# A change to a kernel

A Trainium2 kernel in raw Bass. Each change is traced through the code before it is run; then its result is given, and at the end why.

## The inputs

From the reference program:

~~~python
D_MODEL = 1024
BATCH = 1
SEQ = 256
DEPTH = 1
N_META = 16
GDN_HEADS = 8
GDN_DK = 128
GDN_DV = 128
CONV_WIDTH = 4
CHUNK = 64
ATT_HEADS = 8
ATT_KV_HEADS = 2
ATT_HD = 128
ATT_GROUP = ATT_HEADS // ATT_KV_HEADS
IDX_HEADS = 8
IDX_HD = 64
TOPK_MAX = 256
Q_BLOCK = 128
ROPE_THETA = 10000.0
D_FF = 4 * D_MODEL
EPS = 1e-6
GDN_QK_W = GDN_HEADS * GDN_DK
GDN_V_W = GDN_HEADS * GDN_DV
ATT_Q_W = ATT_HEADS * ATT_HD
ATT_KV_W = ATT_KV_HEADS * ATT_HD
SPLITS = (GDN_QK_W, GDN_QK_W, GDN_V_W, GDN_V_W, GDN_HEADS, GDN_HEADS,
          ATT_Q_W, ATT_KV_W, ATT_KV_W, IDX_HEADS * IDX_HD, IDX_HD, IDX_HEADS,
          D_MODEL, D_MODEL)
N_IN = sum(SPLITS)
GRID_W = 64
CTX_LEN = 256
N_HEADS = 8
HEAD_DIM = D_MODEL // 16
QK_W = N_HEADS * 2 * HEAD_DIM
V_W = N_HEADS * 2 * HEAD_DIM
ATTN_SCALE = HEAD_DIM ** -0.5
ROT_FREQS = HEAD_DIM // 4
ROPE_BASE = 10000.0
LAMBDA_STD = 0.1
F_GROUPS = 4
F_GROUP_DIM = D_MODEL // 8
F_W = F_GROUPS * F_GROUP_DIM
Q_OFF = 0
K_OFF = Q_OFF + QK_W
def setup_inputs(seed=0):
    out = dict(first_inputs(seed))
    for name, value in second_inputs(seed + 1).items():
        if name != "x":
            out[name + "_2"] = value
    return out
def setup_inputs(seed=0):
    import zlib
    import numpy as np
    out = dict(_drawn_inputs(seed))
    spreads = {}
    factors = {'gdn_norm': 3.819,
     'post_mix_norm': 3.606,
     'pre_mlp_norm': 4.044,
     'post_mlp_norm': 4.626,
     'ctx_2': 3.254,
     'b_mod_2': 4.923,
     'norm1_g_2': 8.0,
     'norm2_g_2': 8.0,
     'lam_q1_2': 64.0,
     'lam_k1_2': 8.0,
     'lam_q2_2': 8.0,
     'lam_k2_2': 7.838,
     'subln_g_2': 44.262,
     'b_router_group_2': 8.0,
     'b_router_expert_2': 25.706,
     'final_g_2': 23.389}
    for name, (base, spread) in spreads.items():
        noise = np.random.default_rng([zlib.crc32(name.encode()), seed]).standard_normal(out[name].shape)
        drawn = base * np.exp(spread * noise) if base else spread * noise
        out[name] = __import__('jax').numpy.asarray(drawn.astype(out[name].dtype))
    for name, factor in factors.items():
        out[name] = (out[name] * factor).astype(out[name].dtype)
    return out
~~~

## The kernel

This version passes the check below. Parts that the changes do not touch are left out, as marked.

~~~python
import math
from contextlib import ExitStack
import concourse.bass as bass
import numpy as np
from concourse import mybir
D = 1024
KT = D // 128
META = 16
SEQ = 256
T = META + SEQ
H = 8
CH = 128
NCH = SEQ // CH
NSYS = H * NCH
LEVELS = 7
META_LEVELS = 4
# ... lines 17 to 27 left out
CAP = 64
# ... lines 29 to 32 left out
MOD_TILES = 6 * D // 128
MOD_UNITS = MOD_TILES // 2
# ... lines 35 to 40 left out
C1, C1_W = _layout([("ident", 128), ("ones", 128), ("eps", 1), ("upper", 128), ("rot_att", 128), ("rot_idx", 128),
# ... lines 42 to 46 left out
SM, SM_W = _layout([("g_pre_mix", KT), ("g_post_mix", KT), ("g_pre_mlp", KT), ("g_post_mlp", KT),
                    ("g_n1", KT), ("g_n2", KT), ("g_final", KT), ("conv", 24 * 4), ("gdn_norm", 1),
                    ("subln", 1), ("b_mod", MOD_TILES), ("c", KT * 2), ("dt_bias", H), ("a_log", H),
                    ("b_router", 20)])
# ... lines 51 to 59 stand in the diff
        order += [("gate_a", u), ("bg", u)]
# ... lines 61 to 75 stand in the diff
ORDER = weight_order()
FIRST_EXPERT = ORDER.index(("e_up", 0))
BASE = FIRST_EXPERT // SLOTS
assert len(ORDER) % SLOTS == 0 and FIRST_EXPERT % SLOTS == 0
class Steps:
# ... lines 81 to 85 left out
    def settle(self):
        self.eng.wait_ge(self.sem, self.n)
# ... lines 88 to 91 left out
        self.at, self.full_when, self.free_when = {}, {}, {}
# ... lines 93 to 96 left out
        before = self.freed[bank]
# ... lines 98 to 104 left out
        self.full_when[name] = (self.full[bank], self.filled[bank])
        return self.full[bank]
def build(nc, stream, h_in, ctx_in, c1_in, c2_in, sm_in, ws_in, wr_in, lam_in, out):
    f32 = mybir.dt.float32
    ALU, ACT, AX = mybir.AluOpType, mybir.ActivationFunctionType, mybir.AxisListType.X
    mul, add, sub = ALU.mult, ALU.add, ALU.subtract
    top = ExitStack()
    with top:
        def sb(stack, name, *shape):
            return stack.enter_context(nc.sbuf_tensor(name, list(shape), f32))
        def sem(name):
            return top.enter_context(nc.semaphore(name))
        ring = sb(top, "ring", 128, SLOTS, KT * UNIT_COLS)
        c1 = sb(top, "c1", 128, C1_W)
        sm = sb(top, "sm", 128, SM_W)
        hT = sb(top, "hT", 128, KT, SEQ)
        modT = sb(top, "modT", 128, MOD_TILES, 2)
        silu_c = sb(top, "silu_c", 128, KT, 2)
        a1 = sb(top, "a1", 128, KT, 2)
        a2 = sb(top, "a2", 128, KT)
        rB = sb(top, "rB", 128, T)
        root = sb(top, "root", 128, T)
# ... lines 127 to 131 left out
        def small(name):
            a, w = SM[name]
            return sm[:, a:a + w]
        ident, ones, upper, eps = cst("ident"), cst("ones"), cst("upper"), cst("eps")
        with ExitStack() as mixer:
# ... lines 137 to 139 left out
            with ExitStack() as m:
# ... lines 141 to 148 left out
                low = sb(m, "low", 128, NSYS, 128)
                masked = sb(m, "masked", 128, 2, 512)
                prod = sb(m, "prod", 128, 2, 512)
                state = sb(m, "state", 128, 2, H * 128)
                scr = sb(m, "scr", 128, 2, 1024)
                metas = sb(m, "metas", 128, 10, 128)
# ... lines 155 to 157 left out
            with ExitStack() as m:
# ... lines 159 to 177 left out
                y_dsa = sb(m, "y_dsa", 128, H, SEQ)
        with ExitStack() as rest:
# ... lines 180 to 187 left out
            with ExitStack() as m:
# ... lines 189 to 196 left out
                heads = sb(m, "heads", 128, H, SEQ)
# ... lines 198 to 203 left out
            with ExitStack() as m:
# ... lines 205 to 207 left out
                h2tok = sb(m, "h2tok", 128, 2, D)
                rt = sb(m, "rt", 128, 24, 32)
                slot_of = sb(m, "slot_of", 128, 2, 2)
                gate_of = sb(m, "gate_of", 128, 2, 2)
# ... lines 212 to 218 stand in the diff
                ysT = sb(m, "ysT", 128, KT * 128)
# ... lines 220 to 225 left out
        psum = [top.enter_context(nc.psum_tensor(f"bank{b}", [128, 512], f32)) for b in range(8)]
        banks = Banks([sem(f"bank_full{b}") for b in range(8)], [sem(f"bank_free{b}") for b in range(8)])
# ... lines 228 to 234 left out
        act_step, dve_step, out_stored = sem("act_step"), sem("dve_step"), sem("out_stored")
        block = top.enter_context(nc.Block())
        def full(eng, name):
            eng.wait_ge(*banks.full_when[name])
# ... lines 239 to 241 left out
        def emptied(eng, name, but=0):
            eng.wait_ge(banks.free[banks.at[name]], banks.free_when[name] - but)
        sq_ready = sem("sq_ready")
        silu_ready = sem("silu_ready")
# ... lines 246 to 256 left out
        masked_ready = sem("masked_ready")
# ... lines 258 to 283 left out
        xg_full = [sem(f"xg_full{j}") for j in range(2)]
        xg_ready = [sem(f"xg_ready{j}") for j in range(2)]
# ... lines 286 to 293 left out
        LEVEL_ITEMS = [(l, g) for l in range(LEVELS) for g in (4, 0, 1, 2, 3) if g < 4 or l < META_LEVELS]
# ... lines 295 to 318 left out
        ATT = [(qt, h) for qt in range(2) for h in range(H)]
# ... lines 320 to 332 left out
        def _(pe):
# ... lines 334 to 342 left out
            def take(name, drains=1, bank=None):
                b, before = banks.take(name, drains, bank)
                if before:
                    pe.wait_ge(banks.free[b], before)
                return psum[b]
            def done(name, ins):
                ins.then_inc(banks.fill(name), 1)
            def group(dst, pairs):
                for i, (lhs, rhs) in enumerate(pairs):
                    last = nc.tensor.matmul(dst, lhs, rhs, start=(i == 0), stop=(i == len(pairs) - 1))
                return last
# ... lines 354 to 368 left out
            def mod_unit(u):
                tiles_of_unit("mod", u, silu_c, 2, [("mod", u)])
            def feature_sum(name, src, n, drains=1):
                dst = take(name, drains)
                done(name, group(dst[:, 0:n], [(ones, src[:, k, :]) for k in range(KT)]))
# ... lines 374 to 382 stand in the diff
            dst = take("gba", 2)
            for g, a in enumerate((0, META, META + CH)):
                last = group(dst[:, g * 16:(g + 1) * 16], [(nT[:, k, a:a + 128], gba[:, k, :]) for k in range(KT)])
# ... lines 386 to 389 left out
            for i in range(12):
                n = T if i < 8 else 512
# ... lines 392 to 399 stand in the diff
                last = nc.tensor.matmul(dst[:, ci * 8:(ci + 1) * 8], upper, tok[:, 3, (1 + ci) * 8:(2 + ci) * 8], start=True, stop=True)
# ... lines 401 to 426 left out
            def level_p(n):
                l, g = LEVEL_ITEMS[n]
                pe.wait_ge(masked_ready, n + 1)
# ... lines 430 to 436 left out
            def level_q(n):
# ... lines 438 to 449 left out
                done(("QT", n), last)
            for n in range(len(LEVEL_ITEMS)):
# ... lines 452 to 461 stand in the diff
            emptied(pe, ("QT", LEVEL_ITEMS.index((META_LEVELS - 1, 4))))
            done("meta_v", nc.tensor.matmul(dst[:, 0:128], metas[:, 9, :], metas[:, 7, :], start=True, stop=True))
# ... lines 464 to 555 left out
            def att_logits(n):
                qt, h = ATT[n]
                dst = take(("lg", n))
                done(("lg", n), nc.tensor.matmul(dst[:, 0:nkeys(qt)], aq[:, h, qt * 128:(qt + 1) * 128],
                                                 ak[:, h // 4, 0:nkeys(qt)], start=True, stop=True))
# ... lines 561 to 567 left out
            def att_values(n):
                qt, h = ATT[n]
                emptied(pe, ("pt", n))
                dst = take(("ao", n), 1)
# ... lines 572 to 584 stand in the diff
                    emptied(pe, ("ao", len(ATT) - 1))
                tiles_of_unit("bd", u, y_dsa, SEQ, [("bd", u)])
# ... lines 587 to 598 stand in the diff
            pe.wait_ge(sq_ready, 17)
            feature_sum("ss_ctx", sq, CTX)
            pe.wait_ge(up_ready, 16)
            for cp in range(4):
                dst = take(("down", cp))
                for kg in range(4):
                    s, cnt = unit("down", cp * 4 + kg)
                    for j in range(2):
                        for k in range(KT):
                            last = nc.tensor.matmul(dst[:, j * SEQ:(j + 1) * SEQ], by_k(s)[:, k, j * 128:(j + 1) * 128],
                                                    up[:, kg * KT + k, :], start=(kg == 0 and j == 0 and k == 0),
# ... lines 610 to 624 stand in the diff
                tiles_of_unit("q2", u, lat, SEQ, [("q2", u)])
# ... lines 626 to 648 left out
            def scores2(n):
                qt, h = ATT[n]
                for i in range(2):
                    dst = take(("s2", n, i), 2)
                    done(("s2", n, i), nc.tensor.matmul(dst[:, :], q2[64 * i:64 * i + 64, h, qt * 128:(qt + 1) * 128],
                                                        k2[64 * i:64 * i + 64, h, :], start=True, stop=True))
            def transpose2(n):
                pe.wait_ge(prob_ready, len(ATT) + n + 1)
# ... lines 657 to 660 left out
            def values2(n):
                qt, h = ATT[n]
                emptied(pe, ("at2", n))
                dst = take(("o2", n))
                done(("o2", n), group(dst[:, 0:128], [(v2[:, i, h * 128:(h + 1) * 128], aT[:, n % 2, i * 128:(i + 1) * 128]) for i in range(4)]))
# ... lines 666 to 672 left out
            def dft_tokens(g):
                emptied(pe, ("z", g))
                dst = take(("four", g))
# ... lines 676 to 692 stand in the diff
                done(("hss", j), nc.tensor.matmul(dst[:, :], ones, sq1[:, 2 * j:2 * j + 2, :], start=True, stop=True))
            def four_out(u):
# ... lines 695 to 703 left out
                else:
                    done(("fo", u), last)
            four_slot = [None]
# ... lines 707 to 712 stand in the diff
                tiles_of_unit("gate2f", u, lat, SEQ, [("gate2f", u)])
                if u % 2 == 0:
                    four_slot[0] = unit("fo", u // 2)
                four_out(u)
            pe.wait_ge(merged2_ready, 4)
            for u in range(4):
# ... lines 719 to 724 stand in the diff
            for qt in range(2):
                last = group(dst[:, qt * 20:(qt + 1) * 20], [(h2[:, k, qt * 128:(qt + 1) * 128], wr[:, k, :]) for k in range(KT)])
# ... lines 727 to 738 left out
            done("rank", group(dst[:, 32:48], [(ones, m0), (ones, m1)]))
            for b in range(8):
                pe.wait_ge(banks.free[b], banks.freed[b])
# ... lines 742 to 763 stand in the diff
                        for t in range(2):
                            a = (2 * q + t) * CAP
                            last = group(psum[2 + j][:, a:a + CAP], [(w[:, k, t * 128:(t + 1) * 128], x[:, k, :]) for k in range(KT)])
# ... lines 767 to 781 left out
                for ft in range(KT):
                    if ft % 4 == 0:
                        pe.wait_ge(ysT_ready, 2 * n + (1 + ft // 4))
# ... lines 785 to 793 left out
        def _(sp):
            sp.dma_start(qc[:, :, :], h_in).then_inc(h_loaded, 16)
            sp.dma_start(sm[:, :], sm_in).then_inc(sm_loaded, 16)
            sp.dma_start(c1[:, :], c1_in).then_inc(c1_loaded, 16)
# ... lines 798 to 823 left out
        def _(pool):
            pool.dma_start(ws[:, :], ws_in).then_inc(ws_loaded, 16)
# ... lines 826 to 831 stand in the diff
        @block.scalar
        def _(act):
            step = Steps(act, act_step)
            A = nc.scalar.activation
            def evac(name, dst, width, scale=1.0):
                src = full(act, name)[0:dst.shape[0], 0:width]
                if len(dst.shape) == 3:
                    src = src.rearrange("p (a b) -> p a b", b=dst.shape[2])
                A(dst, src, ACT.Copy, scale=scale).then_inc(free(name), 1)
            def evac_mod(u):
                evac(("mod", u), modT[:, 2 * u:2 * u + 2, :], 4)
            def rms_root(name, n, dst, width=D):
                A(dst, full(act, name)[:, 0:n], ACT.Sqrt, bias=eps, scale=1.0 / width).then_inc(free(name), 1)
            act.wait_ge(sm_loaded, 16)
            A(a1[:, :, :], small("c").rearrange("p (k n) -> p k n", n=2), ACT.Sigmoid).then_inc(sig_ready, 1)
            act.wait_ge(h_loaded, 16)
# ... lines 848 to 855 stand in the diff
            for t in range(24):
                kind, j = CONV_TILES[t]
                emptied(act, (kind, j))
                if t >= 2:
                    act.wait_ge(silu_ready, t)
                A(scr[:, t % 2, 0:T], conv_dst(t), ACT.Sigmoid).then_inc(sig_ready, 1)
            act.wait_ge(silu_ready, 25)
            for i in range(13):
                if i < 12:
# ... lines 865 to 867 left out
                    if i >= 2:
                        act.wait_ge(*banks.full_when[("l2", i - 2)])
                    A(dst if i < 8 else dst.rearrange("p (a b) -> p a b", b=SEQ), src, ACT.Square).then_inc(sq_ready, 1)
                if i >= 1:
                    j = i - 1
                    n = T if j < 8 else 512
# ... lines 874 to 881 stand in the diff
            step.settle()
# ... lines 883 to 885 left out
            A(metas[:, 4, :], metas[:, 4, :], ACT.Exp).then_inc(meta_exp_ready, 1)
            for h in range(H + 1):
                if h < H:
                    act.wait_ge(decay_arg_ready, h + 1)
                    A(scr[:, h % 2, 256:512], full(act, ("GB", h))[:, 0:256], ACT.Exp).then_inc(free(("GB", h)), 1)
# ... lines 891 to 901 left out
            for n, (l, g) in enumerate(LEVEL_ITEMS):
# ... lines 903 to 912 stand in the diff
            for ci in range(NCH):
                for hg in range(2):
                    evac(("vn", ci, hg), scr[:, hg, 512:1024], 512)
                for hg in range(2):
                    evac(("o", ci, hg), y_gdn[:, hg * 4:hg * 4 + 4, ci * 128:(ci + 1) * 128], 512)
            for u in range(4):
                A(inv[:, 4 * u:4 * u + 4, :], full(act, ("gz", u))[:, :].rearrange("p (a b) -> p a b", b=128), ACT.Sigmoid).then_inc(sig_ready, 1)
                act.wait_ge(sig_ready, 26 + u)
                A(k_tail[:, 4 * u:4 * u + 4, :], full(act, ("gz", u))[:, :].rearrange("p (a b) -> p a b", b=128), ACT.Copy).then_inc(free(("gz", u)), 1)
            emptied(act, ("o", NCH - 1, 1))
            A(low[:, :, :], y_gdn[:, :, :].rearrange("p h (c s) -> p (h c) s", s=128), ACT.Square).then_inc(sq_ready, 1)
# ... lines 924 to 940 left out
            for u in range(4):
# ... lines 942 to 948 stand in the diff
                    if n >= 2:
# ... lines 950 to 957 stand in the diff
                        act.wait_ge(*banks.full_when[("ao", k - 2)])
# ... lines 959 to 967 stand in the diff
                A(gate[:, u % 2, :], full(act, ("gate_b", u))[:, :], ACT.Sigmoid).then_inc(free(("gate_b", u)), 1)
            for u in range(4):
                bank = full(act, ("wo", u))[:, :].rearrange("p (a b) -> p a b", b=SEQ)
                ins = A(sq[:, 2 * u:2 * u + 2, :], bank, ACT.Square)
# ... lines 972 to 983 stand in the diff
            act.wait_ge(nM_ready, 1)
            A(sq[:, :, :], ctxT[:, :, :], ACT.Square).then_inc(sq_ready, 1)
            rms_root("ss_ctx", CTX, root[:, 0:CTX])
            for cp in range(4):
                bank = full(act, ("down", cp))[:, :].rearrange("p (a b) -> p a b", b=SEQ)
                ins = A(sq[:, 2 * cp:2 * cp + 2, :], bank, ACT.Square)
# ... lines 990 to 1003 stand in the diff
                evac(("k2", 2 * u), k2[:, 2 * u, :], 512)
                evac(("k2", 2 * u + 1), k2[:, 2 * u + 1, :], 512)
            for u in range(4):
                for tp in range(2):
# ... lines 1008 to 1014 stand in the diff
                        act.wait_ge(*banks.full_when[("at2", n - 2)])
# ... lines 1016 to 1033 stand in the diff
                rms_root(("hss", j), 512, q2[:, 2 * j:2 * j + 2, :].rearrange("p a b -> p (a b)"), 128)
            for u in range(4):
# ... lines 1036 to 1045 stand in the diff
            A(rflat(180, 2), rflat(180, 2), ACT.Exp).then_inc(rexp_ready, 1)
            for qt in range(2):
                for i in range(2):
                    evac(("ht", qt, i), h2tok[:, qt, i * 512:(i + 1) * 512], 512)
            def expert_pass(pair, n):
                act.wait_ge(spread_full, n + 1)
# ... lines 1052 to 1058 stand in the diff
                for j in range(2):
                    act.wait_ge((unit_used, unit_used2)[j][5], n + ((BASE + 1) if j == 0 else 1))
                    A(ys[:, :, j * CAP:(j + 1) * CAP], psum[j][:, :].rearrange("p (a b) -> p a b", b=CAP), ACT.Copy).then_inc(ys_ready, 1)
                for i in range(2):
                    act.wait_ge(ysT_full, 2 * n + (1 + i))
                    A(ysT[:, i * 512:(i + 1) * 512], psum[2 + i][:, :], ACT.Copy).then_inc(ysT_ready, 1)
# ... lines 1065 to 1069 left out
        def _(dve):
            step = Steps(dve, dve_step)
            TT, TS, STT, CP = nc.vector.tensor_tensor, nc.vector.tensor_scalar, nc.vector.scalar_tensor_tensor, nc.vector.tensor_copy
            def split(ap, b):
                return ap.rearrange("p (a b) -> p a b", b=b)
            def over(ap, n):
                return ap.unsqueeze(1).to_broadcast([ap.shape[0], n, ap.shape[1]])
            def each(ap, n):
                return ap.unsqueeze(2).to_broadcast([ap.shape[0], ap.shape[1], n])
# ... lines 1079 to 1091 left out
            TT(silu_c[:, :, :], small("c").rearrange("p (k n) -> p k n", n=2), a1[:, :, :], mul).then_inc(silu_ready, 1)
# ... lines 1093 to 1096 left out
            TT(tok[:, 1, :].rearrange("p (g n) -> p g n", n=8), bank[:, 0:48].rearrange("p (g n) -> p g n", n=16)[:, :, 8:16],
               over(small("dt_bias"), 3), add).then_inc(free("gba"), 1)
# ... lines 1099 to 1102 left out
            def silu(t):
                dve.wait_ge(sig_ready, t + 2)
                TT(conv_dst(t), conv_dst(t), scr[:, t % 2, 0:T], mul).then_inc(silu_ready, 1)
# ... lines 1106 to 1121 left out
            for i in range(12):
# ... lines 1123 to 1129 left out
                else:
                    q = qc[:, 2 * (i - 8):2 * (i - 8) + 2, META:T]
                    STT(q, q, 128.0 ** -0.5, split(r, SEQ), mul, mul).then_inc(normed_ready, 1)
# ... lines 1133 to 1145 left out
            CP(split(metas[:, 3, :], META), vc[:, :, 0:META]).then_inc(tri_ready, 1)
            emptied(dve, "gct", 1)
            TS(tok[:, 6, 0:16], psum[banks.at["gct"]][:, 0:16], -1.0, None, mul).then_inc(free("gct"), 1)
# ... lines 1149 to 1154 left out
            TS(metas[:, 4, :], bank[:, 0:128], mcol[:, 0:1], 0.0, sub, ALU.min).then_inc(meta_arg_ready, 1)
# ... lines 1156 to 1162 left out
            TT(metas[:, 5, :], metas[:, 5, :], bank[:, 128:256], mul).then_inc(free("metaGB"), 1)
            step(TS(metas[:, 6, :], kbank[:, 128:256], mcol[:, 2:3], None, mul))
            TS(metas[:, 7, :], kbank[:, 256:384], mcol[:, 1:2], None, mul).then_inc(free("metaK"), 1)
# ... lines 1166 to 1176 left out
            def decay_use(h):
# ... lines 1178 to 1184 left out
                TT(low[:, 2 * h:2 * h + 2, :], split(bank[:, 0:256], 128), split(dt, 128), mul).then_inc(free(("KQ", h)), 1)
                step(TT(qc[:, h, META:T], qc[:, h, META:T], scr[:, h % 2, 256:512], mul))
                emptied(dve, ("KQ", h))
                TT(low[:, 2 * h:2 * h + 2, :], low[:, 2 * h:2 * h + 2, :], split(full(dve, ("GB", h))[:, 256:512], 128), mul).then_inc(free(("GB", h)), 1)
            for h in range(H + 1):
                if h < H:
                    decay_args(h)
                if h >= 1:
# ... lines 1193 to 1208 stand in the diff
                xt = metas[:, 9:10, :] if g == 4 else invT[:, 4 * g:4 * g + 4, :]
                w = 1 if g == 4 else 4
                if l == 0:
                    emptied(dve, ("P", n))
                    step(TT(x, over(ident, w), split(prod[:, n % 2, 0:w * 128], 128), sub))
                    TT(xt, over(ident, w), split(full(dve, ("QT", n))[:, 0:w * 128], 128), sub).then_inc(free(("QT", n)), 1)
                    return
# ... lines 1216 to 1226 stand in the diff
                    bank = full(dve, ("kS", ci, hg))
# ... lines 1228 to 1259 left out
            for i, (kind, j) in enumerate(ROPES):
# ... lines 1261 to 1267 left out
                TT(split(rot1[:, 0:w * n], n), split(bank[:, 0:w * n], n), over(sin, w), mul).then_inc(free(("rot", i)), 1)
# ... lines 1269 to 1271 left out
                TT(raw, split(rot1[:, 0:w * n], n), split(rot2[:, 0:w * n], n), add).then_inc(roped_ready, 1)
            emptied(dve, "iw")
            for n, (qt, h) in enumerate(ATT):
# ... lines 1275 to 1278 left out
                else:
                    dve.wait_ge(score_ready, n)
                    STT(sc, relu[:, n % 2, 0:nkeys(qt)], iw[:, qt, h:h + 1], sc, mul, add).then_inc(score_ready, 1)
            dve.wait_ge(score_ready, len(ATT))
# ... lines 1283 to 1296 left out
            def merge_a(u):
                emptied(dve, ("gate_a", u))
                TT(merged[:, 2 * u:2 * u + 2, :], split(gate[:, u % 2, :], SEQ), split(full(dve, ("bg", u))[:, :], SEQ), mul).then_inc(free(("bg", u)), 1)
# ... lines 1300 to 1306 left out
            for n in range(len(ATT) + 1):
                if n < len(ATT):
# ... lines 1309 to 1312 left out
                    STT(lmask[:, n % 2, 0:w], full(dve, ("lg", n))[:, 0:w], 128.0 ** -0.5, bias[:, qt, 0:w], mul, add).then_inc(free(("lg", n)), 1)
# ... lines 1314 to 1322 left out
            for u in range(4):
# ... lines 1324 to 1327 left out
                TT(merged[:, 2 * u:2 * u + 2, :], merged[:, 2 * u:2 * u + 2, :], split(gated[:, :], SEQ), add).then_inc(merged_ready, 1)
# ... lines 1329 to 1332 left out
            TT(hT[:, :, :], hT[:, :, :], mix[:, :, :], add).then_inc(h1_ready, 1)
# ... lines 1334 to 1345 left out
            TT(ctxT[:, :, :], ctxT[:, :, :], over(rB[:, 0:CTX], KT), mul).then_inc(h1_ready, 1)
            inv_rms("ss_mlp", SEQ)
            emptied(dve, ("down", 3))
# ... lines 1349 to 1363 stand in the diff
            inv_rms("ss_x", SEQ)
# ... lines 1365 to 1374 left out
            for i in range(8):
# ... lines 1376 to 1379 left out
                TT(split(rot3[:, 0, :], SEQ), split(bank[:, :], SEQ), over(cst2("sin_ax"), 2), mul).then_inc(free(("rot2", i)), 1)
# ... lines 1381 to 1383 left out
                TT(raw, split(rot3[:, 0, :], SEQ), split(rot3[:, 1, :], SEQ), add).then_inc(roped2_ready, 1)
            for n in range(len(ATT) + 1):
                if n < len(ATT):
# ... lines 1387 to 1389 left out
                    dve.wait_ge(banks.free[banks.at[("s2", n, 1)]], banks.free_when[("s2", n, 1)] - 1)
                    TS(st[:, 2:4], st[:, 0:2], 0.125, None, mul).then_inc(nmax_ready, 1)
                if n >= 1:
# ... lines 1393 to 1401 left out
                    STT(esc[:, k % 2, 0, :], esc[:, k % 2, 1, :], st[:, 7:8], esc[:, k % 2, 0, :], mul, add).then_inc(prob_ready, 1)
# ... lines 1403 to 1413 left out
            for u in range(4):
# ... lines 1415 to 1417 left out
                emptied(dve, ("gate2f", u))
                TT(rot3[:, u % 2, :], gate2[:, 1, :], full(dve, ("fo", u))[:, :], mul).then_inc(free(("fo", u)), 1)
# ... lines 1420 to 1425 stand in the diff
                    k = 2 * u + j
                    ins = STT(hT[:, k, :], bank[:, j * SEQ:(j + 1) * SEQ], modT[:, 16 + k, 0:1], hT[:, k, :], mul, add)
# ... lines 1428 to 1433 left out
            for k in range(KT):
                ins = TS(h2[:, k, :], h2[:, k, :], modT[:, 24 + k, 0:1], None, add)
                if k == KT - 1:
# ... lines 1437 to 1442 stand in the diff
            rank = over(rflat(300, 4), 2)
# ... lines 1444 to 1458 left out
            TT(logits, bank[:, 0:40].rearrange("p (q n) -> p q n", n=20), over(small("b_router"), 2), add).then_inc(free("router"), 1)
# ... lines 1460 to 1516 left out
            def expert_pass(pair, n):
# ... lines 1518 to 1533 left out
                for j in range(2):
                    dve.wait_ge(sig_w1_ready[j], n + 1)
                    stp(TT(sg[:, j, :], sg[:, j, :], psum[2 + j][:, 0:4 * CAP], mul))
                    TT(hid[:, j, :, :], split(sg[:, j, :], CAP), split(psum[2 + j][:, 4 * CAP:8 * CAP], CAP), mul).then_inc(hid_ready[j], 1)
# ... lines 1538 to 1682 left out
~~~

## The check

Each version is built for the chip and then run in the instruction-level simulator with its race detector on. The run must end, and the outputs must be finite and agree with the reference within bounds. A version can fail by a data race, a semaphore race, a deadlock, NaN or inf, wrong values, a read of memory that it has not written, or a refusal by the build. The simulator fills memory that was never written with NaN and refuses most reads of bytes that still belong to an earlier tile. The race detector takes semaphore waits and drains, with what follows from them, as order. Queue order serves between TensorE's matmuls and transposes, except in the row-tile case below; on another engine it does not order a compute instruction's write after an earlier compute instruction's read, whatever the distance. It also counts as data races, when nothing orders them, two engines on one PSUM bank and 32-partition quadrant, reads included; two matmuls from different row tiles of one tiling mode into one bank and quadrant; and two Pool instructions in which different Q7 cores both read or both write the same 16 partitions, the cores being counted from each operand's start partition. A wait on an engine's compute instruction covers its earlier compute instructions. Most reads of SBUF or PSUM bytes last written under another tensor's name are refused, padding included.

## Change 1, to the kernel above

~~~diff
--- before.py
+++ after.py
@@ -51,9 +51,8 @@
 C2_AT = C1["upper"][0]
 WS, WS_W = _layout([("gba", KT * 16), ("ik", KT * 128), ("iw", KT * 8)])
 def weight_order():
-    order = [("mod", u) for u in range(4)]
-    order += [("gk", u) for u in range(4)] + [("gv", u) for u in range(4)] + [("gq", u) for u in range(4)]
-    order += [("mod", u) for u in range(4, 16)]
+    order = [("gk", u) for u in range(4)] + [("gv", u) for u in range(4)] + [("gq", u) for u in range(4)]
+    order += [("mod", u) for u in range(6)]
     order += [("gz", u) for u in range(4)] + [("aq", u) for u in range(4)] + [("ak", 0), ("av", 0)]
     order += [("iq", u) for u in range(2)]
     for u in range(4):
@@ -61,15 +60,17 @@
     for u in range(4):
         order += [("gate_b", u), ("bd", u)]
     order += [("wo", u) for u in range(4)]
-    order += [("mod", u) for u in range(16, 20)]
+    order += [("mod", u) for u in range(6, 11)]
     order += [("up", u) for u in range(16)]
     order += [("down", u) for u in range(16)]
-    order += [("mod", u) for u in range(20, 24)]
+    order += [("mod", u) for u in range(11, 16)]
     order += [("q2", u) for u in range(4)] + [("k2", u) for u in range(4)] + [("v2", u) for u in range(4)]
     order += [("f2", u) for u in range(2)]
+    order += [("mod", 16), ("mod", 17)]
     for u in range(4):
-        order += [("gate2a", u), ("ao", u), ("gate2f", u)] + ([("fo", u // 2)] if u % 2 == 0 else [])
+        order += [("gate2a", u)] + ([("mod", 18), ("mod", 19)] if u == 0 else []) + [("ao", u), ("gate2f", u)] + ([("fo", u // 2)] if u % 2 == 0 else [])
     order += [("wo2", u) for u in range(4)]
+    order += [("mod", u) for u in range(20, 24)]
     for e in range(N_EXP):
         order += [("e_up", 4 * e + u) for u in range(4)] + [("e_down", 2 * e + u) for u in range(2)]
     return order
@@ -212,7 +213,7 @@
                 pick = sb(m, "pick", 128, 2, 2 * CAP)
                 pick_gated = sb(m, "pick_gated", 128, 2, 2 * CAP)
                 spread = sb(m, "spread", 128, SEQ)
-                xg = sb(m, "xg", 128, 2, KT * CAP)
+                xg = sb(m, "xg", 128, KT, 2 * CAP)
                 sg = sb(m, "sg", 128, 2, 4 * CAP)
                 hid = sb(m, "hid", 128, 2, 4, CAP)
                 ys = sb(m, "ys", 128, KT, 2 * CAP)
@@ -374,9 +375,6 @@
             pe.wait_ge(c1_loaded, 16)
             pe.wait_ge(sq_ready, 1)
             feature_sum("ss_in", vc[:, :, :], T)
-            pe.wait_ge(silu_ready, 1)
-            for u in range(4):
-                mod_unit(u)
             pe.wait_ge(nT_ready, 1)
             pe.wait_ge(ws_loaded, 16)
             gba = ws[:, 0:KT * 16].rearrange("p (k n) -> p k n", n=16)
@@ -392,8 +390,9 @@
                 pe.wait_ge(sq_ready, 2 + i)
                 dst = take(("l2", i), 1)
                 done(("l2", i), nc.tensor.matmul(dst[:, 0:n], ones, scr[:, i % 2, 0:n], start=True, stop=True))
-                if i % 4 == 3:
-                    mod_unit(4 + i // 4)
+            pe.wait_ge(silu_ready, 1)
+            for u in range(4):
+                mod_unit(u)
             pe.wait_ge(tri_ready, 1)
             dst = take("gct", 2)
             for ci in range(NCH):
@@ -452,10 +451,9 @@
                 level_p(n)
                 if n >= 1:
                     level_q(n - 1)
-                if n % 4 == 3 and 7 + n // 4 < 16:
-                    mod_unit(7 + n // 4)
+            mod_unit(4)
             level_q(len(LEVEL_ITEMS) - 1)
-            mod_unit(15)
+            mod_unit(5)
             assert ORDER[at[0]] == ("gz", 0), ORDER[at[0]]
             pe.wait_ge(scan_ready, 1)
             dst = take("meta_v", 1)
@@ -572,13 +570,14 @@
                 g = h // 4
                 done(("ao", n), group(dst[:, 0:128], [(av[0:m, i, g * 128:(g + 1) * 128], probT[0:m, n % 2, i * 128:(i + 1) * 128])
                                                       for i, (a, m) in enumerate(key_tiles(qt))]))
-            for n in range(len(ATT) + 2):
-                if n < len(ATT):
-                    att_logits(n)
+            att_logits(0)
+            for n in range(len(ATT) + 3):
+                if n + 1 < len(ATT):
+                    att_logits(n + 1)
                 if 1 <= n <= len(ATT):
                     att_transpose(n - 1)
-                if n >= 2:
-                    att_values(n - 2)
+                if n >= 3:
+                    att_values(n - 3)
             for u in range(4):
                 tiles_of_unit("gate_b", u, real, SEQ, [("gate_b", u)])
                 if u == 0:
@@ -587,12 +586,14 @@
             pe.wait_ge(merged_ready, 4)
             for u in range(4):
                 tiles_of_unit("wo", u, merged, SEQ, [("wo", u)])
-            for u in range(16, 20):
-                mod_unit(u)
             pe.wait_ge(sq_ready, 15)
             feature_sum("ss_mix", sq, SEQ)
+            for u in range(6, 9):
+                mod_unit(u)
             pe.wait_ge(sq_ready, 16)
             feature_sum("ss_h1", sq, SEQ)
+            for u in range(9, 11):
+                mod_unit(u)
             pe.wait_ge(nM_ready, 1)
             for u in range(16):
                 tiles_of_unit("up", u, nM, SEQ, [("up", u)])
@@ -610,15 +611,17 @@
                                                     stop=(kg == 3 and k == KT - 1), skip_group_check=True)
                     last.then_inc(unit_used[s], 1)
                 banks.full_when[("down", cp)] = (unit_used[s], cnt)
-            for u in range(20, 24):
-                mod_unit(u)
             pe.wait_ge(lamp_ready, 1)
             dst = take("lam")
             done("lam", nc.tensor.matmul(dst[:, 0:2], ones[0:64, :], lam[0:64, 4:6], start=True, stop=True))
             pe.wait_ge(sq_ready, 18)
             feature_sum("ss_mlp", sq, SEQ)
+            for u in range(11, 14):
+                mod_unit(u)
             pe.wait_ge(sq_ready, 19)
             feature_sum("ss_x", sq1, SEQ)
+            for u in range(14, 16):
+                mod_unit(u)
             pe.wait_ge(hcl_ready, 1)
             lat = hcl[:, :, CTX:CTX + SEQ]
             for u in range(4):
@@ -676,17 +679,20 @@
                 done(("four", g), group(dst[:, 0:SEQ], [(zdft[:, g, nt, p * 128:(p + 1) * 128], dft_n[:, (2 * nt + p) * SEQ:(2 * nt + p + 1) * SEQ])
                                                         for nt in range(2) for p in range(2)]))
             pe.wait_ge(roped2_ready, 8)
-            for n in range(len(ATT) + 2):
-                if n < len(ATT):
-                    scores2(n)
+            scores2(0)
+            for n in range(len(ATT) + 3):
+                if n + 1 < len(ATT):
+                    scores2(n + 1)
+                if n < 2:
+                    mod_unit(16 + n)
                 if 2 <= n < 6:
                     dft_features(n - 2)
                 if 4 <= n < 8:
                     dft_tokens(n - 4)
                 if 1 <= n <= len(ATT):
                     transpose2(n - 1)
-                if n >= 2:
-                    values2(n - 2)
+                if n >= 3:
+                    values2(n - 3)
             pe.wait_ge(sq_ready, 20)
             for j in range(4):
                 dst = take(("hss", j))
@@ -707,6 +713,8 @@
             for u in range(4):
                 tiles_of_unit("gate2a", u, lat, SEQ, [("gate2a", u)])
                 if u == 0:
+                    mod_unit(18)
+                    mod_unit(19)
                     pe.wait_ge(heads_ready, 1)
                     emptied(pe, ("four", 3))
                 tiles_of_unit("ao", u, heads, SEQ, [("ao2", u)])
@@ -719,6 +727,8 @@
                 tiles_of_unit("wo2", u, merged2, SEQ, [("wo2", u)])
             pe.wait_ge(sq_ready, 21)
             feature_sum("ss_x1", sq2, SEQ)
+            for u in range(20, 24):
+                mod_unit(u)
             pe.wait_ge(h2_ready, 1)
             pe.wait_ge(wr_loaded, 16)
             dst = take("router")
@@ -742,22 +752,22 @@
             pe.wait_ge(zeros_ready, 1)
             acc = psum[4:8]
             for b in range(4):
-                nc.tensor.matmul(acc[b][:, :], xg[:, 0, 0:128], xg[:, 1, :], start=True, stop=False, skip_group_check=True)
+                nc.tensor.matmul(acc[b][:, :], xg[:, 0, :], xg[:, 4:8, :], start=True, stop=False, skip_group_check=True)
             def expert_pass(pair, n):
                 loaded = [16 * (pair + (BASE + 1)), 16 * (pair + 1)]
                 pe.wait_ge(pick_ready, n + 1)
                 for qt in range(2):
                     last = nc.tensor.transpose(psum[2][:, qt * 128:(qt + 1) * 128], pick_gated[:, qt, :], ident)
                 last.then_inc(spread_full, 1)
-                for j in range(2):
-                    for ft in range(KT):
-                        last = group(psum[j][:, ft * CAP:(ft + 1) * CAP],
-                                     [(h2tok[:, qt, ft * 128:(ft + 1) * 128], pick[:, qt, j * CAP:(j + 1) * CAP]) for qt in range(2)])
-                    last.then_inc(xg_full[j], 1)
+                for ft in range(KT):
+                    last = group(psum[ft // 4][:, (ft % 4) * 2 * CAP:(ft % 4 + 1) * 2 * CAP],
+                                 [(h2tok[:, qt, ft * 128:(ft + 1) * 128], pick[:, qt, :]) for qt in range(2)])
+                    if ft % 4 == 3:
+                        last.then_inc(xg_full[ft // 4], 1)
                 pe.wait_ge(spread_ready, n + 1)
                 for j in range(2):
-                    pe.wait_ge(xg_ready[j], n + 1)
-                    x = xg[:, j, :].rearrange("p (k c) -> p k c", c=CAP)
+                    pe.wait_ge(xg_ready[1 - j], n + 1)
+                    x = xg[:, :, j * CAP:(j + 1) * CAP]
                     for q in range(4):
                         pe.wait_ge((unit_loaded, unit_loaded2)[j][q], loaded[j])
                         w = (ring, ring2)[j][:, q, :].rearrange("p (k n) -> p k n", n=UNIT_COLS)
@@ -826,6 +836,17 @@
             pool.dma_start(hT[:, :, :], h_in[:, :, META:T]).then_inc(res_loaded, 16)
             pool.dma_start(wr[:, :, :], wr_in).then_inc(wr_loaded, 16)
             pool.dma_start(lam[0:64, 0:4], lam_in).then_inc(lam_loaded, 16)
+            emptied(pool, ("GB", H - 1))
+            for n, (l, g) in enumerate(LEVEL_ITEMS):
+                if n >= 2:
+                    pool.wait_ge(*banks.full_when[("P", n - 2)])
+                a, _w = C1["levels"]
+                m = c1[:, a + 128 * l:a + 128 * (l + 1)]
+                if g == 4:
+                    nc.gpsimd.tensor_tensor(masked[:, n % 2, 0:128], metas[:, 5, :], m, mul).then_inc(masked_ready, 1)
+                else:
+                    nc.gpsimd.tensor_tensor(masked[:, n % 2, :].rearrange("p (a b) -> p a b", b=128), low[:, 4 * g:4 * g + 4, :],
+                                            m.unsqueeze(1).to_broadcast([128, 4, 128]), mul).then_inc(masked_ready, 1)
             pool.wait_ge(merged_ready, 4)
             pool.dma_start(ctxT[:, :, :], ctx_in).then_inc(ctx_loaded, 16)
             pool.dma_start(c2[:, :], c2_in).then_inc(c2_loaded, 16)
@@ -848,8 +869,6 @@
             A(vc[:, :, :], qc[:, :, :], ACT.Square).then_inc(sq_ready, 1)
             act.wait_ge(c1_loaded, 16)
             rms_root("ss_in", T, root[:, :])
-            for u in range(4):
-                evac_mod(u)
             bank = full(act, "gba")
             A(tok[:, 0, :].rearrange("p (g n) -> p g n", n=8), bank[:, 0:48].rearrange("p (g n) -> p g n", n=16)[:, :, 0:8],
               ACT.Sigmoid).then_inc(free("gba"), 1)
@@ -874,8 +893,8 @@
                     if j >= 2:
                         act.wait_ge(normed_ready, j - 1)
                     A(scr[:, j % 2, 512:512 + n], full(act, ("l2", j))[:, 0:n], ACT.Sqrt, bias=eps).then_inc(free(("l2", j)), 1)
-                    if j % 4 == 3:
-                        evac_mod(4 + j // 4)
+            for u in range(4):
+                evac_mod(u)
             act.wait_ge(absx_ready, 1)
             step(A(tok[:, 2, :], tok[:, 2, :], ACT.Exp, scale=-1.0))
             step(A(tok[:, 7, 0:8], small("a_log"), ACT.Exp))
@@ -903,10 +922,12 @@
                 w = 512 if g < 4 else 128
                 if n >= 2:
                     act.wait_ge(*banks.full_when[("QT", n - 2)])
+                    if LEVEL_ITEMS[n - 2][0] == 0:
+                        emptied(act, ("QT", n - 2))
                 evac(("P", n), prod[:, n % 2, 0:w], w)
-                if n % 4 == 3:
-                    evac_mod(7 + n // 4)
-            evac_mod(15)
+                if n == len(LEVEL_ITEMS) - 1:
+                    evac_mod(4)
+            evac_mod(5)
             evac("meta_v", metas[:, 3, :], 128)
             for hg in range(2):
                 evac(("S0", hg), state[:, 0, hg * 512:(hg + 1) * 512], 512)
@@ -942,7 +963,7 @@
                 if u >= 2:
                     emptied(act, ("bg", u - 2))
                 A(gate[:, u % 2, :], full(act, ("gate_a", u))[:, :], ACT.Sigmoid).then_inc(free(("gate_a", u)), 1)
-            for n in range(len(ATT) + 2):
+            for n in range(len(ATT) + 4):
                 if n < len(ATT):
                     qt, h = ATT[n]
                     act.wait_ge(nmax_ready, n + 1)
@@ -950,8 +971,8 @@
                         act.wait_ge(*banks.full_when[("pt", n - 2)])
                     A(prob[:, n % 2, 0:nkeys(qt)], lmask[:, n % 2, 0:nkeys(qt)], ACT.Exp, bias=stat[:, n % 2, 0:1],
                       accum_out=stat[:, n % 2, 1:2]).then_inc(pexp_ready, 1)
-                if 1 <= n <= len(ATT):
-                    k = n - 1
+                if 2 <= n < len(ATT) + 2:
+                    k = n - 2
                     qt, h = ATT[k]
                     bank = full(act, ("pt", k))
                     if k >= 2:
@@ -959,9 +980,9 @@
                     nt = len(key_tiles(qt)) - 1
                     step(A(probT[:, k % 2, 0:nt * 128], bank[:, 0:nt * 128], ACT.Copy))
                     A(probT[0:META, k % 2, nt * 128:(nt + 1) * 128], bank[0:META, nt * 128:(nt + 1) * 128], ACT.Copy).then_inc(free(("pt", k)), 1)
-                if n >= 2:
-                    qt, h = ATT[n - 2]
-                    evac(("ao", n - 2), y_dsa[:, h, qt * 128:(qt + 1) * 128], 128)
+                if n >= 4:
+                    qt, h = ATT[n - 4]
+                    evac(("ao", n - 4), y_dsa[:, h, qt * 128:(qt + 1) * 128], 128)
             for u in range(4):
                 if u >= 2:
                     emptied(act, ("bd", u - 2))
@@ -972,12 +993,14 @@
                 if u == 3:
                     ins.then_inc(sq_ready, 1)
                 evac(("wo", u), mix[:, 2 * u:2 * u + 2, :], 512)
-            for u in range(16, 20):
+            rms_root("ss_mix", SEQ, root[:, 0:SEQ])
+            for u in range(6, 9):
                 evac_mod(u)
-            rms_root("ss_mix", SEQ, root[:, 0:SEQ])
             act.wait_ge(h1_ready, 1)
             A(sq[:, :, :], hT[:, :, :], ACT.Square).then_inc(sq_ready, 1)
             rms_root("ss_h1", SEQ, root[:, 0:SEQ])
+            for u in range(9, 11):
+                evac_mod(u)
             for u in range(16):
                 A(up[:, 2 * u:2 * u + 2, :], full(act, ("up", u))[:, :].rearrange("p (a b) -> p a b", b=SEQ), ACT.Relu).then_inc(free(("up", u)), 1)
             act.wait_ge(ctx_loaded, 16)
@@ -990,14 +1013,16 @@
                 if cp == 3:
                     ins.then_inc(sq_ready, 1)
                 evac(("down", cp), mix[:, 2 * cp:2 * cp + 2, :], 512)
-            for u in range(20, 24):
-                evac_mod(u)
             A(lam[:, 6:8], full(act, "lam")[:, 0:2], ACT.Exp).then_inc(free("lam"), 1)
             act.wait_ge(h1_ready, 2)
             rms_root("ss_mlp", SEQ, root[:, 0:SEQ])
+            for u in range(11, 14):
+                evac_mod(u)
             act.wait_ge(h1_ready, 3)
             A(sq1[:, :, :], hT[:, :, :], ACT.Square).then_inc(sq_ready, 1)
             rms_root("ss_x", SEQ, root[:, 0:SEQ])
+            for u in range(14, 16):
+                evac_mod(u)
             for u in range(4):
                 evac(("q2", u), q2[:, 2 * u:2 * u + 2, :], 512)
             for u in range(4):
@@ -1008,7 +1033,7 @@
                     evac(("v2", u, tp), v2[:, 2 * tp:2 * tp + 2, u * 256:(u + 1) * 256], 512)
             for u in range(2):
                 evac(("f2", u), f2[:, 2 * u:2 * u + 2, :], 512)
-            for n in range(len(ATT) + 2):
+            for n in range(len(ATT) + 4):
                 if n < len(ATT):
                     act.wait_ge(nmax_ready, len(ATT) + n + 1)
                     if n >= 2:
@@ -1016,18 +1041,20 @@
                     for i in range(2):
                         A(esc[:, n % 2, i, :], full(act, ("s2", n, i))[:, :], ACT.Exp, bias=stat2[:, n % 2, 2 + i:3 + i], scale=0.125,
                           accum_out=stat2[:, n % 2, 4 + i:5 + i]).then_inc(free(("s2", n, i)), 1)
+                if n < 2:
+                    evac_mod(16 + n)
                 if 2 <= n < 6:
                     evac(("z", n - 2), zdft[:, n - 2, :, :], 512)
                 if 4 <= n < 8:
                     evac(("four", n - 4), four[:, n - 4, :], SEQ)
-                if 1 <= n <= len(ATT):
-                    k = n - 1
+                if 2 <= n < len(ATT) + 2:
+                    k = n - 2
                     if k >= 2:
                         act.wait_ge(*banks.full_when[("o2", k - 2)])
                     evac(("at2", k), aT[:, k % 2, :], 512)
-                if n >= 2:
-                    qt, h = ATT[n - 2]
-                    evac(("o2", n - 2), heads[:, h, qt * 128:(qt + 1) * 128], 128)
+                if n >= 4:
+                    qt, h = ATT[n - 4]
+                    evac(("o2", n - 4), heads[:, h, qt * 128:(qt + 1) * 128], 128)
             emptied(act, ("o2", len(ATT) - 1))
             A(sq1[:, :, :], heads[:, :, :], ACT.Square).then_inc(sq_ready, 1)
             for j in range(4):
@@ -1036,10 +1063,15 @@
                 if u >= 1:
                     act.wait_ge(merged2_ready, u)
                 A(gate2[:, 0, :], full(act, ("gate2a", u))[:, :], ACT.Sigmoid).then_inc(free(("gate2a", u)), 1)
+                if u == 0:
+                    evac_mod(18)
+                    evac_mod(19)
                 A(gate2[:, 1, :], full(act, ("gate2f", u))[:, :], ACT.Sigmoid).then_inc(free(("gate2f", u)), 1)
             emptied(act, ("wo2", 3))
             A(sq2[:, :, :], hT[:, :, :], ACT.Square).then_inc(sq_ready, 1)
             rms_root("ss_x1", SEQ, root[:, 0:SEQ])
+            for u in range(20, 24):
+                evac_mod(u)
             act.wait_ge(rexp_arg_ready, 1)
             A(rflat(80, 8), rflat(80, 8), ACT.Exp).then_inc(rexp_ready, 1)
             act.wait_ge(rexp_arg_ready, 2)
@@ -1052,7 +1084,7 @@
                 A(spread[:, :], psum[2][:, 0:SEQ], ACT.Copy).then_inc(spread_ready, 1)
                 for j in range(2):
                     act.wait_ge(xg_full[j], n + 1)
-                    A(xg[:, j, :], psum[j][:, :], ACT.Copy).then_inc(xg_ready[j], 1)
+                    A(xg[:, 4 * j:4 * j + 4, :], psum[j][:, :].rearrange("p (a b) -> p a b", b=2 * CAP), ACT.Copy).then_inc(xg_ready[j], 1)
                 for j in range(2):
                     act.wait_ge((unit_used, unit_used2)[j][3], n + ((BASE + 1) if j == 0 else 1))
                     A(sg[:, j, :], psum[2 + j][:, 0:4 * CAP], ACT.Sigmoid).then_inc(sig_w1_ready[j], 1)
@@ -1193,16 +1225,6 @@
                     decay_use(h - 1)
             emptied(dve, ("TR", H - 1))
             TT(split(scr[:, 0, :], 128), over(metas[:, 6, :], H), each(cst("head_rows"), 128), mul).then_inc(scan_ready, 1)
-            def mask_level(n):
-                l, g = LEVEL_ITEMS[n]
-                if n >= 2:
-                    dve.wait_ge(*banks.full_when[("P", n - 2)])
-                a, _w = C1["levels"]
-                m = c1[:, a + 128 * l:a + 128 * (l + 1)]
-                if g == 4:
-                    TT(masked[:, n % 2, 0:128], metas[:, 5, :], m, mul).then_inc(masked_ready, 1)
-                else:
-                    TT(split(masked[:, n % 2, :], 128), low[:, 4 * g:4 * g + 4, :], over(m, 4), mul).then_inc(masked_ready, 1)
             def update_inverse(n):
                 l, g = LEVEL_ITEMS[n]
                 x = metas[:, 8:9, :] if g == 4 else inv[:, 4 * g:4 * g + 4, :]
@@ -1216,11 +1238,7 @@
                 if ("Q", n) in banks.at:
                     TT(x, x, split(full(dve, ("Q", n))[:, 0:w * 128], 128), sub).then_inc(free(("Q", n)), 1)
                 TT(xt, xt, split(full(dve, ("QT", n))[:, 0:w * 128], 128), sub).then_inc(free(("QT", n)), 1)
-            emptied(dve, ("GB", H - 1))
-            mask_level(0)
             for n in range(len(LEVEL_ITEMS)):
-                if n + 1 < len(LEVEL_ITEMS):
-                    mask_level(n + 1)
                 update_inverse(n)
             for ci in range(NCH):
                 for hg in range(2):
@@ -1349,15 +1367,16 @@
             scaled(mix, mix, small("g_post_mlp"), SEQ)
             step.settle()
             TT(hT[:, :, :], hT[:, :, :], mix[:, :, :], add).then_inc(h1_ready, 1)
-            emptied(dve, ("mod", MOD_UNITS - 1))
-            step(TT(modT[:, :, :], modT[:, :, :], each(small("b_mod"), 2), add))
+            def mod_bias(a, b):
+                emptied(dve, ("mod", b // 2 - 1))
+                step(TT(modT[:, a:b, :], modT[:, a:b, :], each(small("b_mod")[:, a:b], 2), add))
+            mod_bias(0, 16)
             emptied(dve, "lam")
             step(TT(lam[:, 4:5], lam[:, 7:8], lam[:, 6:7], sub))
             step(TS(small("subln"), small("subln"), 1.0 - LAM_INIT, None, mul))
             step.settle()
             step(TS(lam[:, 5:6], lam[:, 4:5], -LAM_INIT, None, add))
             step(STT(a1[:, :, :], modT[:, 8:16, :], 1.0, each(small("g_n1"), 2), add, mul))
-            step(STT(a2[:, :], modT[:, 32:40, 0], 1.0, small("g_n2"), add, mul))
             step.settle()
             for k in range(KT):
                 step(TS(hcl[:, k, 0:CTX], ctxT[:, k, :], a1[:, k, 1:2], modT[:, k, 1:2], mul, add))
@@ -1420,6 +1439,9 @@
                 emptied(dve, ("ao2", u))
                 emptied(dve, ("fo", u))
                 TT(m, m, rot3[:, u % 2, :], add).then_inc(merged2_ready, 1)
+            mod_bias(16, 40)
+            step.settle()
+            step(STT(a2[:, :], modT[:, 32:40, 0], 1.0, small("g_n2"), add, mul))
             for u in range(4):
                 bank = full(dve, ("wo2", u))
                 for j in range(2):
@@ -1437,6 +1459,7 @@
                     ins.then_inc(h2_ready, 1)
                 else:
                     step(ins)
+            mod_bias(40, 48)
             nc.vector.memset(xg[:, :, :], 0.0).then_inc(zeros_ready, 1)
             for j in range(4):
                 step(nc.vector.memset(rflat(300 + j, 1), float(4 - j)))
~~~

### Trace

1. Diff in order.
 - `weight_order`: mod units are split 0–5, 6–10, 11–15, 16–17, 18–19, 20–23.
 - `xg` changes from `[2, KT*CAP]` to `[KT, 2*CAP]`.
 - PE: mod units 0–3 move behind `l2`; 4 and 5 go at the end of the level loop; the rest follow the sums, `scores2`, `gate2a` and `ss_x1`.
 - PE: both attention loops issue logits one trip ahead and values one trip later.
 - PE expert pass: gathers both experts per feature tile into banks 0 and 1.
 - Pool: takes over the `masked` products.
 - ACT: evacuations follow the new PE order; `pt`/`at2` shift by one and `ao`/`o2` by two; one new wait on `QT`; `xg` copied by feature halves.
 - DVE: `mask_level` goes with its waits; `mod_bias` works in three ranges; `a2` moves later.

2. Ring order. Unit counts are 6+5+5+2+2+4 = 24, so `len(ORDER)`, `FIRST_EXPERT` and `BASE` are unchanged. PE consumes gq, mod 0–3, mod 4, mod 5, then gz, matching the assert `ORDER[at[0]] == ("gz", 0)`. Later: wo, mod 6–8, 9–10, up; down, mod 11–13, 14–15, q2; f2, mod 16, 17, gate2a 0, mod 18, 19, ao 0, gate2f 0, fo 0; wo2, mod 20–23, experts. Each agrees with the list. The SP loop is left out.

3. ACT order against PE order. After twelve `l2` roots ACT evacuates mod 0–3, while PE issues them before waiting on `tri_ready`. `evac_mod(4)` follows P(last); PE issues mod 4 after P(last) and before the last Q. At `ss_mix`, ACT does the root and mod 6–8, then waits `h1_ready`; PE issues mods 6–8 before `sq_ready` 16. The `ss_mlp`/`ss_x` pair has the same form. No cycle.

4. Pool masks: are the inputs written and ordered? `emptied(pool, ("GB", H - 1))` waits for both drains of GB(7). DVE's drain sits on its last product into `low`, and `metas[:, 5, :]` was finished earlier, at `metaGB`. A wait on that instruction covers both. `c1` arrived before the work that led there. `banks.free_when` is filled because the PE body is built first. The operands are SBUF fp32 from partition 0, so the Trainium skill's ban on GpSimd touching PSUM is respected, and each core keeps the same 16 partitions.

5. Reuse of `masked`. n=0 and 1 write slots 0 and 1. n=2 waits for P(0) full, the matmul that read slot 0; the last item waits for P(last-2). PE waits `masked_ready >= n + 1`, incremented only by Pool. Later overwriting of `low` by the ACT square follows Pool → PE → P → ACT.

6. What did the removed DVE waits hold? Formerly mask(n) came after `update_inverse(n-2)` on DVE, so evacuation P(n) could not overwrite `prod` while level 0 was reading it. Now ACT could do P(2) while DVE reads `prod[:, 0]` for n=0. The added line `emptied(act, ("QT", n - 2))` for level 0 closes it: the QT free increment is on the second TT, after the one that reads `prod`. For n-2=4 (the last level-0 item) n=6 waits too; from n-2=5 on DVE reads no `prod` in the printed lines. The removed `emptied` on GB is implied by P(0), which needs Pool's mask.

7. Cycle in the levels? P(n) on ACT needs update(n-2), which needs QT(n-2), issued in PE trip n-1. Pool for n needs P(n-2). Everything points backwards.

8. First attention. PE: lg(0); trip n: lg(n+1), pt(n-1), ao(n-3), n to 18. ACT: exp(n), pt(n-2), ao(n-4), n to 19; all 16 items are covered. Does values(n-3) find its evacuation? pt(n-3) is copied in ACT trip n-1, which needs nmax for lg(n-1), pt(n-3) and ao(n-5), all issued by PE trip n-1. `probT[k%2]` waits for ao(k-2) full; `prob[n%2]` waits for pt(n-2). `stat` reuse is held because pt(n-2) follows `prob_ready`, which follows DVE's use. `bd` still waits for ao(15). The rule in `Banks.take` is partly left out; with eight banks in rotation, ao(n-3) meets lg(n-1), drained in DVE trip n-1. Closed.

9. Second attention, most crowded trips. Takes numbered: s0=0,1; s1=2,3; mod16=4; s2=5,6; mod17=7; at0=8; s3=9,10; z0=11; at1=12; s4=13,14; z1=15; at2=16; o0=17; s5=18,19; z2=20; four0=21; at3=22; o1=23. four0 meets position 13, s4, whose exp needs at2 (16), issued. s6 at 24,25 meets at2 and o0, evacuated in ACT trip 4 after z2 and four0, both issued. z3 at 26 meets s5, needing at3 (22), issued. s8 at 36 meets at4, freed in ACT trip 6 after four2 (32). In a late trip s(n+1) meets s(n-1). `aT` waits for o2(k-2). No cycle is seen.

10. `mod_bias`. (0,16) waits unit 7; `a1` and the shifts read tiles 0–15. (16,40) waits unit 19, tiles 38–39, evacuated in ACT's u=0 gate step. `step.settle()` precedes `a2` and the reads of `modT[:, 16 + k]`. Is `a2` complete before use? It gets no printed settle. It precedes the wo2 drains on DVE; ACT waits `emptied(act, ("wo2", 3))` before the square, and `ss_x1`'s root must come back before DVE normalizes, so it is covered. (40,48) waits unit 23, issued by PE before `h2_ready` is waited on and evacuated after `ss_x1`. Ranges in flight on ACT are disjoint from the range biased.

11. Experts. Tile ft writes bank ft//4, columns (ft%4)*128 to +128, 512 in all; both experts lie side by side, and `xg[:, 4j:4j+4, :]` receives them. Each group closes before the next start, so cleared bits do not change finished data, as the Trainium skill's PSUM page states. Does expert 0 see both halves? It waits `xg_ready[1 - 0]`, the later ACT copy, which covers the earlier; expert 1's wait on `xg_ready[0]` is already met. So bank 0 is also read out before down-projection 0 overwrites it. The next pass's copies wait on PE matmuls behind all readers. The zero matmul takes 128 columns stationary and `xg[:, 4:8, :]`, 512 moving, all zeroed by the memset.

12. Weighing: no printed line yields a fault. The riskiest new access is ACT's overwrite of `prod` against DVE's level-0 read, closed by the new `emptied` on `QT`; the riskiest order is `xg`, closed by `xg_ready[1 - j]`. What remains is the hidden SP and bank code. The forecast is a pass.

Verdict before the run: it passes the check (chance of passing: 86 in 100).

### Result

The version passed the check.

## Why change 1 passed

A near version failed with a data race:

~~~text
RaceCondition: Single-core race (core 0)
WRITE(prod) without proper synchronization with prior op READ(prod) which is DVE instruction #244, but this WRITE is only synchronized with DVE instructions through #242.
Prior Instruction I-6179 : DVE TensorTensor wait:S[bank_free5]>=10 out=[dt.float32@metas_set+1024:[[1280, 128], [1, 128]]] in=[dt.float32@c1_set:[[3433, 128], [1, 128]], dt.float32@prod_set:[[1024, 128], [1, 128]]] op=AluOpType.subtract  update:S[dve_step]++1
[cut]
~~~

From that version to this one:

~~~diff
--- before.py
+++ after.py
@@ -923,4 +923,6 @@
                 if n >= 2:
                     act.wait_ge(*banks.full_when[("QT", n - 2)])
+                    if LEVEL_ITEMS[n - 2][0] == 0:
+                        emptied(act, ("QT", n - 2))
                 evac(("P", n), prod[:, n % 2, 0:w], w)
                 if n == len(LEVEL_ITEMS) - 1:
~~~

The weakest place is the reuse of `prod[:, n % 2]` at level 0, where DVE reads the slot as an operand of the first subtraction in `update_inverse`. In the kernel before the change, `mask_level(2)` stood on DVE after `update_inverse(0)`. P(2) needed its `masked_ready`, so ACT could not write slot 0 before that read had finished. With the masks on Pool, item 2 waits only for P(0) full, and ACT's wait for QT(0) full speaks for PE alone.

`emptied(act, ("QT", n - 2))` restores the order. The QT free increment sits on the second TT, after the one that reads `prod`, and the check's text says that a wait on an engine's compute instruction covers its earlier compute instructions. Only items 0 to 4 are level 0, so the condition guards evacuations 2 to 6. Later updates read no `prod` in the printed lines.

The near version lacks exactly those two added lines. Its message names an overwrite of `prod` against the read by DVE #244, synchronized only through #242. #244 reads `ident` and slot 0 and writes `metas` at offset 1024, which is `metas[:, 8, :]`, so it is item 0, level 0, g 4. The message does not print the writer; evacuation P(2) is likely. The deciding rule, that a write after another engine's read needs a wait covering that read, comes from the message and the check's text.

The trace in hindsight. The forecast was right. Step 6 decided it: it found the order that left with `mask_level`, and the `QT` wait that replaced it. The near run confirms the hazard.

Step 7 is false where it says "P(n) on ACT needs update(n-2)": the wait is there only when item n-2 is level 0, thus for n = 2 to 6; afterwards ACT needs only QT(n-2) full. The finding of no cycle is unaffected.

Steps 8 and 9 rested on the partly hidden `Banks.take`, and step 8's `stat` argument on hidden transpose and DVE lines. The simulator pass settles, for its own run, the doubts about hidden bank and SP code; a chip run is not run.

To carry over. When work that fed a semaphore moves to another engine, list the earlier reads on the old engine that its increment also covered, and find a new wait for each buffer reused behind it, as with `prod` here.
